# A change to a kernel

A Trainium2 kernel in raw Bass. Each change is traced through the code before it is run; then its result is given, and at the end why.

## The inputs

From the reference program:

~~~python
D_MODEL = 1024
BATCH = 1
SEQ = 512
DEPTH = 2
N_EVEN = (DEPTH + 1) // 2
N_ODD = DEPTH // 2
EPS = 1e-6
RET_HEADS = 4
RET_DK = 64
RET_DV = 128
RET_CHUNK = 128
ROPE_BASE = 10000.0
SB_HEADS = 8
SB_DH = 64
SB_BLOCK = 128
HG_HEADS = 4
HG_DK = 128
HG_DV = 128
HG_CHUNK = 16
LRU_WIDTH = 512
LRU_BLOCKS = 8
LRU_BW = LRU_WIDTH // LRU_BLOCKS
CONV_W = 4
LRU_C = 8.0
RET_QK = RET_HEADS * RET_DK
RET_V = RET_HEADS * RET_DV
SB_W = SB_HEADS * SB_DH
EVEN_SIZES = (RET_QK, RET_QK, RET_V, RET_V, SB_W, SB_W, SB_W, SB_W)
EVEN_IN = sum(EVEN_SIZES)
EVEN_MIX = RET_V + SB_W
HG_KW = HG_HEADS * HG_DK
HG_VW = HG_HEADS * HG_DV
ODD_SIZES = (HG_KW, HG_KW, HG_VW, HG_VW, LRU_WIDTH, LRU_WIDTH)
ODD_IN = sum(ODD_SIZES)
ODD_MIX = HG_VW + LRU_WIDTH
CHUNK = 64
Q_BLOCK = 128
RMS_EPS = 1e-6
LN_EPS = 1e-5
ROPE_THETA = 500000.0
ROPE_FRACTION = 4
DIFF_HEADS = D_MODEL // 256
DIFF_HEAD_DIM = 64
DIFF_WIDTH = DIFF_HEADS * 2 * DIFF_HEAD_DIM
CONV_CHANNELS = D_MODEL - DIFF_WIDTH
def setup_inputs(seed=0):
    out = dict(first_inputs(seed))
    for name, value in second_inputs(seed + 1).items():
        if name != "x":
            out[name + "_2"] = value
    return out
def setup_inputs(seed=0):
    import zlib
    import numpy as np
    out = dict(_drawn_inputs(seed))
    spreads = {}
    factors = {'lru_b_a': 8.0,
     'lru_b_x': 8.0,
     'l0_mix_pre_2': 2.997,
     'l0_mix_post_2': 4.586,
     'l0_lambda_q1_2': 8.0,
     'l0_lambda_k1_2': 2.816,
     'l0_subln_2': 5.475,
     'l0_dw_b_2': 2.994,
     'l0_conv_ln_g_2': 6.013,
     'l0_conv_ln_b_2': 5.709,
     'l0_ffn_pre_2': 4.205,
     'l0_ffn_post_2': 6.075,
     'l1_mix_pre_2': 5.314,
     'l1_mix_post_2': 24.255,
     'l1_a_re_2': 64.0,
     'l1_a_im_2': 27.192,
     'l1_log_dt_2': 30.0,
     'l1_b_re_2': 39.528,
     'l1_b_im_2': 37.12,
     'l1_c_re_2': 38.24,
     'l1_c_im_2': 37.624,
     'l1_b_glu_2': 64.0,
     'l1_q_norm_2': 8.0,
     'l1_kv_norm_2': 7.259,
     'l1_ffn_pre_2': 15.855,
     'l1_ffn_post_2': 33.86}
    for name, (base, spread) in spreads.items():
        noise = np.random.default_rng([zlib.crc32(name.encode()), seed]).standard_normal(out[name].shape)
        drawn = base * np.exp(spread * noise) if base else spread * noise
        out[name] = __import__('jax').numpy.asarray(drawn.astype(out[name].dtype))
    for name, factor in factors.items():
        out[name] = (out[name] * factor).astype(out[name].dtype)
    return out
~~~

## The kernel

This version passes the check below. Parts that the changes do not touch are left out, as marked.

~~~python
from contextlib import ExitStack
import numpy as np
import concourse.bass as bass
from concourse import mybir
from concourse.alu_op_type import AluOpType as ALU
F32 = mybir.dt.float32
F32R = mybir.dt.float32r
U32 = mybir.dt.uint32
ACT = mybir.ActivationFunctionType
AX = mybir.AxisListType.X
MUL, ADD, SUB = ALU.mult, ALU.add, ALU.subtract
EXP_LN, SIGMOID = "natural_log_exp_and_others", "sigmoid_and_others"
T = 512
D = 1024
KT = D // 128
DFF = 2816
FT = DFF // 128
THIRDS = [(0, 8), (8, 15), (15, 22)]
SLOT = 8
# ... lines 20 to 27 stand in the diff
STAGES = ["even", "odd", "diff", "ffn0", "ssm", "ffn1"]
VECS = [
# ... lines 30 to 35 left out
VOFF, NVEC = {}, 0
for _n, _k in VECS:
# ... lines 38 to 43 stand in the diff
    s, t = i[:, None], i[None, :]
    m = {
        "ident": s == t, "ones": np.ones((128, 128)), "tri": -1.0 * (s >= t),
        "negones": -np.ones((128, 128)), "smask": s < t, "sneg": NEG * (s >= t),
# ... lines 48 to 71 left out
    steps = np.broadcast_to(np.concatenate([32 * np.arange(16), np.arange(32)]), (128, 48))
# ... lines 73 to 75 left out
    c = {"mats": mats, "levels": levels, "rope1": rope1, "rope2": rope2, "steps": steps, "dec": dec}
    return {k: np.ascontiguousarray(v, np.float32) for k, v in c.items()}
# ... lines 78 to 83 stand in the diff
    out = []
    for n, g in enumerate(gs):
# ... lines 86 to 100 left out
def closing(nk):
    return groups([("o", d) for d in range(KT)], nk, "oe") + [("on",)]
def steps_even():
    sq, sk = ([(g, j) for j in range(4)] for g in ("sq", "sk"))
    out = opening(sq[0], sq[1]) + [("e", sq[0]), ("e", sq[1])] + groups(sq[2:] + sk, 8, "e")
    out += [("t", "sv", k) for k in range(8)] + [("te", "sv", i) for i in range(4)]
    others = groups([("sg", j) for j in range(4)], 8, "e", "ga", "gb", "gc")
# ... lines 108 to 115 left out
    for h in range(4):
        for i in range(5):
            if i < 4:
                ret.append(("rz", h, i))
            if i:
                ret.append(("rv", h, i - 1))
        ret += [("rn1", h), ("rn2", h), ("rn3", h)]
# ... lines 123 to 134 stand in the diff
    out += group(lx[2], 8, ("bd", 1), ("e", lx[2])) + group(lx[3], 8, ("bd", 2), ("e", lx[3]), ("bd", 3))
    lru = []
# ... lines 137 to 158 left out
def steps_diff():
# ... lines 160 to 167 left out
    values = [[(n, h) for n in ("v1", "v2", "v3") for h in (2 * i, 2 * i + 1)] for i in range(2)]
# ... lines 169 to 232 left out
def weights(stage, g):
    kind, j = g[0], g[-1]
    if stage == "even":
        first = {"rq": 0, "sq": 1536, "sk": 2048, "sg": 3072, "rg": 1024, "rv": 512, "sv": 2560}
        if kind in "op":
# ... lines 238 to 241 left out
        if kind in "op":
# ... lines 243 to 249 left out
        if kind in ("o", "d"):
            return (f"{layer}_w_down_2", THIRDS[g[1] if kind == "d" else 2][0], 128 * j)
        return (f"{layer}_w_{'gate' if kind == 'fg' else 'up'}_2", 0, 128 * j)
    if kind in ("o", "p"):
# ... lines 254 to 256 left out
    if kind in ("un", "ur"):
        return ("l1_w_uq_2", 0, ("n" if kind == "un" else "r", j))
    if kind in ("kn", "vw"):
# ... lines 260 to 263 left out
    for stage in STAGES:
        for step in STEPS[stage]:
# ... lines 266 to 274 left out
ORDER, PLACE = weight_order()
NSLOT = -(-len(ORDER) // SLOT)
ENDS = {at // SLOT: key for key, at in PLACE.items()}
BEGINS = {}
for _key, _at in PLACE.items():
    BEGINS.setdefault(_at // SLOT, _key)
STARTS = {key: s for s, key in BEGINS.items()}
BANKS = {
# ... lines 283 to 290 left out
def bank(stage, g):
    of = BANKS[stage][g[0]]
    return of[g[-1] % len(of)]
class Signal:
    def __init__(self, sem):
        self.sem, self.n, self.at, self.known = sem, 0, {}, False
    def up(self, *name):
        self.n += 1
        self.at[name] = self.n
        return 1
    def __getitem__(self, name):
        name = name if isinstance(name, tuple) else (name,)
        return self.at[name] if self.known else self.at.get(name, 1)
    def restart(self):
        self.n, self.known = 0, True
# ... lines 306 to 314 left out
    def __init__(self, arena, at=0):
        self.arena, self.at = arena, at
# ... lines 317 to 322 left out
def cut(i, n=1):
    return slice(128 * i, 128 * (i + n))
# ... lines 325 to 335 left out
BEFORE = dict(zip(STAGES[1:], STAGES))
# ... lines 337 to 340 left out
def program(nc, io):
    with ExitStack() as ctx:
        def sb(name, shape, dt=F32):
            return ctx.enter_context(nc.sbuf_tensor(name, shape, dt))
        def sem(name):
            return ctx.enter_context(nc.semaphore(name))
        ps = [ctx.enter_context(nc.psum_tensor(f"ps{i}", [128, 512], F32)) for i in range(8)]
        x = sb("x", [128, KT, T])
        def twice(name):
            at = -(-nc.sbuf_base // 32) * 32
            split = sb(name, [128, KT, T], F32R)
            return split, nc.alloc_sbuf_tensor_at(name + "_scratch", [128, KT, T], F32, offset=at)
        (hh, hh_), (hl, hl_), (mh, mh_), (ml, ml_) = (twice(n) for n in ("hh", "hl", "mh", "ml"))
        raw = sb("raw", [128, NRAW, SLOT * 128])
# ... lines 355 to 377 stand in the diff
        used = [8]
# ... lines 379 to 388 left out
        busy = {}
        def claim(e, b):
            if b in busy:
                signal, name = busy.pop(b)
                e.wait_ge(signal.sem, signal[name])
        def tile(stage, step, n=1):
# ... lines 395 to 402 left out
                e.wait_ge(split.sem, split["wl", STARTS[stage, step]])
# ... lines 404 to 410 left out
                e.wait_ge(split.sem, split["wl", STARTS[stage, step]])
# ... lines 412 to 419 left out
        def pe_norms(e, stage, step):
            s, kind = S[stage], step[0]
            pe, dve, act = s.pe, s.dve, s.act
            if kind == "sq":
                k = step[1]
                if k == 0:
# ... lines 426 to 431 stand in the diff
            elif kind == "rs":
                e.wait_ge(act.sem, act["rb_pre"])
                for i in range(4):
                    p = e.transpose(ps[7][:, cut(i)], rb_pre[:, cut(i)], M("ident"))
                p.then_inc(pe.sem, pe.up("rcol"))
                busy[7] = (dve, ("rcol",))
            elif kind == "on":
                claim(e, 7)
                e.wait_ge(dve.sem, dve["acc", KT - 2])
                e.matmul(ps[7][:], M("ones"), acc, start=True, stop=False)
                e.wait_ge(act.sem, act["oe", KT - 1])
                e.matmul(ps[7][:], M("ones"), sqr[(KT - 1) % 2], start=False, stop=True).then_inc(pe.sem, pe.up("on"))
                busy[7] = (act, ("rb_post_ln",))
# ... lines 445 to 450 stand in the diff
            if kind == "hi":
                k = step[1]
                if stage == "even":
# ... lines 454 to 456 left out
                e.activation(hh[:, k, :], x[:, k, :], ACT.Copy, scale=V(PRE[stage], k)).then_inc(act.sem, act.up("hi", k))
                if k >= 2:
                    e.wait_ge(pe.sem, pe["sq", k - 2])
                e.activation(sqr[k % 2], x[:, k, :], ACT.Square).then_inc(act.sem, act.up("square", k))
            elif kind == "rs":
                e.wait_ge(pe.sem, pe["sq", KT - 1])
# ... lines 463 to 485 left out
        def update(e, stage, dve, d, last=""):
# ... lines 487 to 532 left out
        cv = Carve(arena)
        e_rope, e_dec = cv(2, T), cv(4, T)
        oret = cv(4, T)
        sk, sv = cv(4, T), cv(4, T)
        rqk = [cv(T) for _ in range(4)]
        e_tmp = [cv(T) for _ in range(4)]
        spb, wb = [cv(1280) for _ in range(2)], [cv(T) for _ in range(2)]
        gt = [cv(T), cv(T)]
        rv, sq = mh_[:, 0:4, :], mh_[:, 4:8, :]
# ... lines 542 to 551 left out
        def pe_even(e):
            s = S["even"]
            pe, dve, act = s.pe, s.dve, s.act
            for step in STEPS["even"]:
# ... lines 556 to 589 left out
                elif kind == "rv":
                    _, h, i = step
                    if i == 0:
                        claim(e, 7)
                        e.wait_ge(act.sem, act["te", "rv", 3])
                    e.wait_ge(dve.sem, dve["rz", h, i])
                    e.matmul(ps[7][:, 128 * i:T], rv[:, i, cut(h)], scores(h, i)[:, 0:T - 128 * i], start=(i == 0),
                             stop=(i == 3)).then_inc(pe.sem, pe.up(*step))
                elif kind == "rn2":
                    h = step[1]
# ... lines 600 to 634 stand in the diff
                    pe_norms(e, "even", step)
        def dve_even(e):
            s = S["even"]
            pe, dve, act = s.pe, s.dve, s.act
            e.wait_ge(s_vec, 16)
            for step in STEPS["even"]:
                kind = step[0]
                if kind == "e":
                    g = step[1]
                    of, j, p = g[0], g[1], ps[bank("even", g)][:]
# ... lines 645 to 666 left out
                    e.wait_ge(pe.sem, pe["ra", j])
# ... lines 668 to 678 left out
                        e.wait_ge(pe.sem, pe["rv", h, i - 2])
                    elif h >= 2:
                        e.wait_ge(dve.sem, dve["rn3", h - 2])
                    e.wait_ge(pe.sem, pe["rz", h, i])
                    e.tensor_tensor(scores(h, i)[:, 0:n], ps[2 + i % 2][:, 0:n], e_dec[:, h, 0:n], MUL).then_inc(
                        dve.sem, dve.up("rz", h, i))
# ... lines 685 to 699 left out
                elif kind == "gx":
                    j = step[1]
                    e.wait_ge(dve.sem, dve["gated", ("rg", j)])
                    e.wait_ge(dve.sem, dve["rn3", j])
# ... lines 704 to 717 stand in the diff
                        e.wait_ge(dve.sem, dve["softplus", lane, j, n])
                        e.tensor_tensor(sp[:, 0:128], sp[:, 0:128], M("smask"), MUL).then_inc(
# ... lines 720 to 726 stand in the diff
                    e.tensor_tensor(ml[:, 4 + j, :], mixed_at(4 + j), mh[:, 4 + j, :].bitcast(F32), SUB).then_inc(
                        dve.sem, dve.up("mixed", 4 + j))
                else:
                    dve_norms(e, "even", step, 4)
        def act_even(e):
            s = S["even"]
            pe, dve, act = s.pe, s.dve, s.act
# ... lines 734 to 739 stand in the diff
                    if of == "sv" and i == 0:
                        e.wait_ge(dve.sem, dve["rcol"])
                    e.wait_ge(pe.sem, pe["t", of, 7])
                    e.activation((rv if of == "rv" else sv)[:, i, :], ps[i][:], ACT.Copy, scale=rcol[:, i:i + 1]).then_inc(
                        act.sem, act.up(*step))
                elif kind == "rn1":
                    h = step[1]
                    e.wait_ge(pe.sem, pe["rv", h, 3])
                    e.activation(oret[:, h, :], ps[7][:], ACT.Copy).then_inc(act.sem, act.up("rn_copy", h))
# ... lines 749 to 751 left out
                    e.wait_ge(pe.sem, pe["rn2", h])
# ... lines 753 to 756 left out
                elif kind == "ga":
                    g = step[1]
                    t, n = gt[gate_nr(g) % 2], gate_nr(g)
                    if n >= 2:
                        before = (("sg", "rg")[(n - 2) // 4], (n - 2) % 4)
# ... lines 762 to 768 left out
                elif kind == "gb":
# ... lines 770 to 772 left out
                    e.activation(t, t, ACT.Exp).then_inc(act.sem, act.up("gate_exp", g))
                elif kind == "gx":
                    j = step[1]
                    if j == 0:
                        e.wait_ge(pe.sem, pe["rv", 3, 3])
                    e.wait_ge(dve.sem, dve["mix", j])
                    e.activation(mh[:, j, :], mixed_at(j), ACT.Copy).then_inc(act.sem, act.up("mix", j))
                elif kind == "pe":
# ... lines 781 to 812 stand in the diff
                    e.activation(mh[:, 4 + j, :], mixed_at(4 + j), ACT.Copy).then_inc(act.sem, act.up("mix", 4 + j))
                else:
                    act_norms(e, "even", step)
        cv = Carve(arena)
        OG, levels = cv(4, T), cv(len(LEVELS), 128)
# ... lines 818 to 824 stand in the diff
        dgs, offs = [cv(T) for _ in range(4)], [cv(768) for _ in range(4)]
        a4 = lx[:, :, PAD:]
# ... lines 827 to 841 left out
        def pe_odd(e):
            s = S["odd"]
            pe, dve, act, pool = s.pe, s.dve, s.act, s.pool
            for step in STEPS["odd"]:
# ... lines 846 to 876 left out
                    e.wait_ge(dve.sem, dve["summed", h, 3])
# ... lines 878 to 909 left out
                elif kind == "hv":
                    h, at = step[1], 0
# ... lines 912 to 915 left out
                    for st in range(4):
                        v, n = v4[:, st, cut(h)], T - 128 * (st + 1)
                        p = e.matmul(ps[b][:, cut(st)], v, dgs[h][:, cut(st)], start=(st == 0), stop=True, skip_group_check=True)
                        if n:
                            p = e.matmul(ps[b][:, T - n:T], v, offs[h][:, at:at + n], start=(st == 0), stop=True,
                                         skip_group_check=True)
# ... lines 922 to 930 left out
        def dve_odd(e):
            s = S["odd"]
            pe, dve, act, pool = s.pe, s.dve, s.act, s.pool
            for step in STEPS["odd"]:
                kind = step[0]
                if kind == "e":
                    g = step[1]
                    of, j, p = g[0], g[1], ps[bank("odd", g)][:]
# ... lines 939 to 1039 left out
                        e.wait_ge(dve.sem, dve["summed", j - 2, 3])
# ... lines 1041 to 1049 left out
                    e.wait_ge(act.sem, act["softplus", j])
# ... lines 1051 to 1056 left out
                            dve.sem, dve.up("summed", j, i))
# ... lines 1058 to 1062 left out
                    e.tensor_tensor(fours(dgs[h]), fours(ps[2 + h][:]), mask4(M("ident")), MUL).then_inc(dve.sem, dve.up("h0", h))
# ... lines 1064 to 1071 left out
                        e.wait_ge(dve.sem, dve["summed", h, 3])
# ... lines 1073 to 1097 left out
                elif kind == "hn3":
# ... lines 1099 to 1106 left out
                    e.tensor_tensor(ml[:, h, :], q, mh[:, h, :].bitcast(F32), SUB).then_inc(dve.sem, dve.up("mixed", h))
                else:
                    dve_norms(e, "odd", step, 4)
        def act_odd(e):
# ... lines 1111 to 1116 stand in the diff
                    if i == 0:
                        e.wait_ge(dve.sem, dve["rcol"])
                    e.wait_ge(pe.sem, pe["t", "hv", 7])
                    e.activation(v4[:, i, :], ps[i][:], ACT.Copy, scale=rcol[:, i:i + 1]).then_inc(act.sem, act.up(*step))
                elif kind == "bd" and step[1] == 0:
                    e.activation(e_, lam, ACT.Abs).then_inc(act.sem, act.up("lam_abs"))
                    e.wait_ge(act.sem, act["lam_abs"])
                    e.activation(e_, e_, ACT.Exp, scale=-1.0).then_inc(act.sem, act.up("lam_exp"))
                    e.wait_ge(dve.sem, dve["lb_shifted"])
                    e.activation(lb, lb, ACT.Exp).then_inc(act.sem, act.up("lb_exp"))
# ... lines 1127 to 1132 left out
                elif kind == "e" and step[1][0] in ("gl", "gg"):
                    g = step[1]
                    before = gate_before(g)
# ... lines 1136 to 1139 left out
                elif kind == "lm":
                    _, j, i = step
                    e.wait_ge(pe.sem, pe["lm", j, i])
                    e.activation((rr, ig)[i][:, j, :], ps[4 + (2 * j + i) % 4][:], ACT.Sigmoid, scale=1.0,
                                 bias=V(("ba", "bx")[i], j)).then_inc(act.sem, act.up("lm", j, i))
# ... lines 1145 to 1185 left out
                    e.activation(a, a, ACT.Ln, scale=1.0, bias=C(1.0)).then_inc(act.sem, act.up("softplus", j))
# ... lines 1187 to 1191 left out
                    e.activation(hh_[:, g[1], :], ps[bank("odd", g)][:], ACT.Copy).then_inc(act.sem, act.up("e", g))
# ... lines 1193 to 1234 left out
        def pool_odd(e, step):
# ... lines 1236 to 1246 left out
            elif kind == "hd":
# ... lines 1248 to 1250 left out
                if lev % 2:
# ... lines 1252 to 1254 left out
                    e.wait_ge(dve.sem, dve["summed", h, 3])
                    e.tensor_tensor(g, c, mid, SUB).then_inc(pool.sem, pool.up("from_middle", h, lev))
# ... lines 1257 to 1262 left out
        cv = Carve(arena)
        d_rope = cv(2, T)
# ... lines 1265 to 1271 stand in the diff
        d_col = [little(4) for _ in range(4)]
        def unit(n):
# ... lines 1274 to 1283 left out
        def pe_diff(e):
            s = S["diff"]
            pe, dve, act = s.pe, s.dve, s.act
            for step in STEPS["diff"]:
# ... lines 1288 to 1305 left out
                elif kind == "ra":
# ... lines 1307 to 1309 left out
                    e.matmul(ps[6][:], M("P2"), rotating(g)[1], start=True, stop=True).then_inc(pe.sem, pe.up("ra", g))
                    busy[6] = (dve, ("ra_sin", g))
                elif kind == "lb":
                    claim(e, 6)
                    e.wait_ge(dve.sem, dve["lq"])
                    e.matmul(ps[6][:, 0:2], M("ones"), lq[:, 0:2], start=True, stop=True).then_inc(pe.sem, pe.up("lb"))
                    busy[6] = (act, ("lb",))
                elif kind == "r1":
# ... lines 1318 to 1328 stand in the diff
                    n = step[1]
                    h, qt, w = unit(n)
                    claim(e, 7)
# ... lines 1332 to 1340 left out
                    e.wait_ge(act.sem, act["te", "dv", 3])
# ... lines 1342 to 1355 left out
                        e.wait_ge(dve.sem, dve["cv", j, 30])
                        p = e.matmul(ps[4][:], M("ones"), yb[:, j, :], start=(j == 0), stop=(j == 3))
                    p.then_inc(pe.sem, pe.up("sum"))
# ... lines 1359 to 1368 left out
        def dve_diff(e):
            s = S["diff"]
            pe, dve, act, pool = s.pe, s.dve, s.act, s.pool
            for step in STEPS["diff"]:
                kind = step[0]
                if kind == "e":
                    g = step[1]
                    of, j, p = g[0], g[1], ps[bank("diff", g)][:]
# ... lines 1377 to 1385 left out
                    else:
                        before = rotating_before(g)
# ... lines 1388 to 1400 left out
                    e.wait_ge(pe.sem, pe["ra", g])
# ... lines 1402 to 1420 left out
                        e.wait_ge(dve.sem, dve["cv", j, q - 1])
# ... lines 1422 to 1427 left out
                        e.wait_ge(pe.sem, pe["r1", n, c])
# ... lines 1429 to 1451 left out
                    e.wait_ge(pe.sem, pe["sum"])
# ... lines 1453 to 1455 left out
                elif kind == "fn":
# ... lines 1457 to 1468 left out
                    elif n == 3:
# ... lines 1470 to 1472 left out
                        e.tensor_tensor(ml[:, 4 + j, :], yj, mh[:, 4 + j, :].bitcast(F32), SUB).then_inc(
                            dve.sem, dve.up("mixed", 4 + j))
                else:
                    dve_norms(e, "diff", step, 8)
        def act_diff(e):
# ... lines 1478 to 1483 stand in the diff
                    if g[1] == 0:
# ... lines 1485 to 1488 left out
                elif kind == "te":
                    _, of, i = step
                    e.wait_ge(dve.sem, dve["rcol"])
                    e.wait_ge(pe.sem, pe["t", of, 7])
                    e.activation(dv4[:, i, :], ps[i][:], ACT.Copy, scale=rcol[:, i:i + 1]).then_inc(act.sem, act.up(*step))
# ... lines 1494 to 1570 left out
        cv = Carve(arena)
# ... lines 1572 to 1597 left out
        def dve_ffn(e, stage):
            s = S[stage]
            pe, dve, act = s.pe, s.dve, s.act
            for step in STEPS[stage]:
# ... lines 1602 to 1616 left out
                elif kind == "e3":
# ... lines 1618 to 1620 left out
                    e.tensor_tensor(ml[:, i, :], f_up[f % 2], mh[:, i, :].bitcast(F32), SUB).then_inc(dve.sem, dve.up("mixed", f))
# ... lines 1622 to 1628 left out
                    dve_norms(e, stage, step, THIRDS[2][1] - THIRDS[2][0])
        def act_ffn(e, stage):
# ... lines 1631 to 1636 stand in the diff
                    if f == 0:
                        e.preload_act_table_set(SIGMOID)
                    e.wait_ge(dve.sem, dve["e", ("fg", f)])
                    e.activation(f_sig[f % 2], f_gate[f % 2], ACT.Sigmoid).then_inc(act.sem, act.up("sigmoid", f))
                elif kind == "e3":
                    f = step[1]
                    t, a, _ = third_of(f)
                    if f == a and t:
                        of = THIRDS[t - 1]
                        e.wait_ge(pe.sem, pe["w", ("d", t - 1, KT - 1), of[1] - of[0] - 1])
# ... lines 1647 to 1650 left out
                elif kind == "de" and step[1][1] == 0:
# ... lines 1652 to 1654 left out
                    e.activation(y[:, g[2], :], ps[bank(stage, g)][:], ACT.Copy).then_inc(act.sem, act.up("e", g))
                else:
                    act_norms(e, stage, step)
        cv = Carve(arena)
# ... lines 1659 to 1661 left out
        kr, z, su = cv(T), cv(2, T), cv(2, T)
        c2 = cv(2, 8 * 32)
# ... lines 1664 to 1670 stand in the diff
            sets[1][3][:, 2 * i:2 * i + 2, :].rearrange("p a b -> p (a b)") for i in range(2)]
        s_rt = [nrm[:, 2, :], nrm[:, 3, :]]
# ... lines 1673 to 1677 left out
        angle_at, beside = [spare[8:10], spare[10:12], spare[12:14]], spare[14]
# ... lines 1679 to 1686 left out
        def pe_ssm(e):
            s = S["ssm"]
            pe, dve, act, pool = s.pe, s.dve, s.act, s.pool
            for step in STEPS["ssm"]:
# ... lines 1691 to 1697 left out
                elif kind == "w":
                    _, g, k = step
                    of, b = g[0], bank("ssm", g)
# ... lines 1701 to 1728 left out
                        e.wait_ge(split.sem, split["wl", STARTS["ssm", step]])
                    a, l = tile("ssm", step)
# ... lines 1731 to 1759 left out
                elif kind == "r1":
                    n = step[1]
                    h, qt, w = unit(n)
                    g, lane, b = h // 2, h % 2, 2 + n % 2
# ... lines 1764 to 1766 left out
                    e.wait_ge(dve.sem, dve["q_rotated", g])
                    if n == 0:
# ... lines 1769 to 1775 stand in the diff
                    h, qt, w = unit(n)
                    claim(e, 4)
# ... lines 1778 to 1917 left out
        def dve_ssm(e):
            s = S["ssm"]
            pe, dve, act, pool = s.pe, s.dve, s.act, s.pool
            for step in STEPS["ssm"]:
                kind = step[0]
                if kind == "e" and step[1][0] in ("cq", "ckv", "kr", "su"):
                    g = step[1]
                    of, j = g
                    to = {"cq": cq[:, j, :], "ckv": ckv, "kr": kraw, "su": su[:, j, :]}[of]
                    e.wait_ge(pe.sem, pe["w", g, 7])
                    e.tensor_tensor(to, ps[bank("ssm", g)][:], rb_pre, MUL).then_inc(dve.sem, dve.up("e", g))
# ... lines 1929 to 1974 left out
                    e.wait_ge(pe.sem, pe["r1", n])
# ... lines 1976 to 2045 left out
                    e.wait_ge(act.sem, act["z_ln", j])
# ... lines 2047 to 2056 left out
                elif kind == "ze":
                    j = step[1]
                    e.wait_ge(act.sem, act["ze", j])
                    e.tensor_tensor(s_pt[j], s_pt[j], z[:, j, :], MUL).then_inc(dve.sem, dve.up("mix", j))
                    e.wait_ge(act.sem, act["mix", j])
                    e.tensor_tensor(ml[:, j, :], s_pt[j], mh[:, j, :].bitcast(F32), SUB).then_inc(dve.sem, dve.up("mixed", j))
                else:
                    dve_norms(e, "ssm", step, 2)
        def act_ssm(e):
# ... lines 2066 to 2071 stand in the diff
                    b = j % 2 if of == "vw" else bank("ssm", g)
                    qn, _, kn, v2 = sets[(j if of == "ur" else j // 2) % 2]
                    if g == ("un", 4):
                        e.wait_ge(pe.sem, pe["v1", 3])
                    if of == "un":
                        e.wait_ge(pe.sem, pe["w", g, 1])
                        e.activation(qn[:, j % 2, :], ps[b][:], ACT.Copy).then_inc(act.sem, act.up("e", g))
# ... lines 2079 to 2156 left out
                    e.activation(w6, w5, ACT.Abs).then_inc(act.sem, act.up("z_abs", j))
                    e.wait_ge(act.sem, act["z_abs", j])
                    e.activation(w6, w6, ACT.Exp, scale=-1.0).then_inc(act.sem, act.up("z_exp", j))
                    e.wait_ge(act.sem, act["z_exp", j])
                    e.activation(w6, w6, ACT.Ln, scale=1.0, bias=C(1.0)).then_inc(act.sem, act.up("z_ln", j))
# ... lines 2162 to 2173 left out
                    e.activation(y[:, g[1], :], ps[bank("ssm", g)][:], ACT.Copy).then_inc(act.sem, act.up("e", g))
# ... lines 2175 to 2187 left out
        def pool_ssm(e, step):
            s = S["ssm"]
            pe, dve, act, pool = s.pe, s.dve, s.act, s.pool
            if step[0] == "an":
                i = step[1]
                c_, s_ = angle_at[i % 3]
                def high(v):
                    return v[:, i, 0:16].rearrange("p (a o) -> p a o", o=1).to_broadcast([128, 16, 32])
                def low(v):
# ... lines 2197 to 2222 left out
        def vector_program(e):
            for j, v in enumerate((1e-6, 1e-5, 1.0)):
                e.memset(small[:, j:j + 1], v).then_inc(consts.sem, consts.up("set", j))
# ... lines 2226 to 2230 left out
            dve_ffn(e, "ffn1")
            for d in range(KT):
# ... lines 2233 to 2238 stand in the diff
            act_ffn(e, "ffn0")
# ... lines 2240 to 2253 stand in the diff
            for stage in STAGES:
                for step in STEPS[stage]:
                    if (stage, step) in STARTS and 0 < STARTS[stage, step] <= NSLOT - NHL:
# ... lines 2257 to 2265 left out
                e.wait_ge(split.sem, split["wl", n - NRAW])
            e.dma_start(raw[:, n % NRAW, :], io["w"][n]).then_inc(s_raw[n % NRAW], 16)
        def load_aux(e, name, to, of=None):
            e.dma_start(to, io[of or name]).then_inc(s_aux[name], 16)
        def sync_program(e):
# ... lines 2271 to 2279 left out
            at = NRAW
            for stage in STAGES:
                if stage in ("odd", "diff", "ssm"):
                    before = S[BEFORE[stage]]
# ... lines 2284 to 2406 left out
~~~

## The check

Each version is built for the chip and then run in the instruction-level simulator with its race detector on. The run must end, and the outputs must be finite and agree with the reference within bounds. A version can fail by a data race, a semaphore race, a deadlock, NaN or inf, wrong values, a read of memory that it has not written, or a refusal by the build. The simulator fills memory that was never written with NaN and refuses most reads of bytes that still belong to an earlier tile.

## Change 1, to the kernel above

~~~diff
--- before.py
+++ after.py
@@ -20,8 +20,8 @@
 NRAW = 3
 NHL = 3
 EPS = 1e-6
-NEG = -1e30
-AW = 18640
+NEG = -2.0 ** 100
+AW = 18000
 WS = 384
 PAD = 4
 CW = 30
@@ -38,6 +38,7 @@
     VOFF[_n] = NVEC
     NVEC += _k
 MATS = ["ident", "ones", "tri", "negones", "smask", "sneg", "cneg", "P1", "P2"]
+EXACT = ["ident", "sneg", "cneg", "tri", "negones"]
 LEVELS = ["L1", "L2", "L4", "L8", "L16", "L32", "L64"]
 def constants():
     i = np.arange(128)
@@ -78,6 +79,17 @@
 def merge(*lists):
     at = [((i + 0.5) / len(x), n, i, s) for n, x in enumerate(lists) for i, s in enumerate(x)]
     return [v[3] for v in sorted(at, key=lambda v: v[:3])]
+LONG = {"w": 0.69, "t": 2.8, "ra": 0.9, "rz": 0.6, "rv": 0.6, "rn2": 0.9}
+def beside(steps, bursts, *apart):
+    scale = sum(LONG.get(s[0], 0) for s in steps) / sum(apart[n % len(apart)] for n in range(len(bursts)))
+    out, now, due, todo = [], 0.0, 0.0, list(bursts)
+    for s in steps:
+        while todo and now >= due:
+            due += scale * apart[(len(bursts) - len(todo)) % len(apart)]
+            out += todo.pop(0)
+        out.append(s)
+        now += LONG.get(s[0], 0)
+    return out + sum(todo, [])
 def group(g, nk, *then):
     return [("w", g, k) for k in range(nk)] + list(then)
 def groups(gs, nk, *kinds):
@@ -123,12 +135,12 @@
     others += merge(groups([("rg", j) for j in range(4)], 8, "e", "ga", "gb", "gc"), ret)
     others += [("gx", j) for j in range(4)]
     part = groups([("p", d) for d in range(KT)], 4, "pe")
-    stick = []
+    stick, before = [], []
     for j in range(4):
-        for i in range(6):
-            stick += [("st", lane, j, i) for lane in range(2)]
-        stick += [("sf", j)]
-    return out + merge(others + part[:-10], stick) + part[-10:] + closing(4)
+        for n in (3, 2, 1, 0):
+            stick += [[("sz", j, n)] + before, [("ss", j, n)]]
+            before = [("sp", j, n)] + ([] if n else [("sf", j)])
+    return out + beside(others + part[:-10], stick, 5.4, 2.7) + before + part[-10:] + closing(4)
 def steps_odd():
     lx = [("lx", j) for j in range(4)]
     out = opening(lx[0], lx[1]) + [("e", lx[0]), ("e", lx[1]), ("bd", 0)]
@@ -355,23 +367,26 @@
         wh, wl = sb("wh", [128, NHL, SLOT * 128], F32R), sb("wl", [128, NHL, SLOT * 128], F32R)
         vec = sb("vec", [128, NVEC])
         mats = sb("mats", [128, len(MATS), 128])
+        mats_exact = sb("mats_exact", [128, len(EXACT), 128], F32R)
         small = sb("small", [128, 320])
         nrm = sb("nrm", [128, 6, T])
         arena = sb("arena", [128, AW])
         S = {name: Stage(sem, name) for name in STAGES}
         s_raw = [sem(f"weights_landed{i}") for i in range(NRAW)]
-        split = Signal(sem("weights_split"))
+        rounded, split = Signal(sem("weights_rounded")), Signal(sem("weights_split"))
         s_vec, s_mats = sem("vec_landed"), sem("mats_landed")
         s_x = [sem(f"x{k}_landed") for k in range(KT)]
         aux = ("rope1", "dec", "lw", "levels", "rope2", "rope1b", "steps", "bb", "cc")
         s_aux = {n: sem(f"{n}_landed") for n in aux}
         s_out = [sem(f"out{k}_stored") for k in range(KT)]
         consts = Signal(sem("constants_set"))
-        every = [split, consts] + [v for st in S.values() for v in (st.pe, st.dve, st.act, st.pool)]
+        every = [rounded, split, consts] + [v for st in S.values() for v in (st.pe, st.dve, st.act, st.pool)]
         def V(name, i=0, n=1):
             return vec[:, VOFF[name] + i:VOFF[name] + i + n]
         def M(name):
             return mats[:, MATS.index(name), :]
+        def R(name):
+            return mats_exact[:, EXACT.index(name), :]
         def C(v):
             i = (1e-6, 1e-5, 1.0).index(v)
             return small[:, i:i + 1]
@@ -426,6 +441,7 @@
                     claim(e, 7)
                     if stage == "even":
                         e.wait_ge(s_mats, 16)
+                        e.wait_ge(consts.sem, consts[EXACT[-1]])
                 e.wait_ge(act.sem, act["square", k])
                 e.matmul(ps[7][:], M("ones"), sqr[k % 2], start=(k == 0), stop=(k == KT - 1)).then_inc(
                     pe.sem, pe.up("sq", k))
@@ -445,6 +461,15 @@
             else:
                 return False
             return True
+        def round_slot(e, n):
+            e.wait_ge(s_raw[n % NRAW], 16 * (n // NRAW + 1))
+            if n >= NHL:
+                stage, step = ENDS[n - NHL]
+                e.wait_ge(S[stage].pe.sem, S[stage].pe[step])
+            e.activation(wh[:, n % NHL, :], raw[:, n % NRAW, :], ACT.Copy).then_inc(rounded.sem, rounded.up(n))
+        def round_ahead(e, stage, step):
+            if (stage, step) in STARTS and 0 < STARTS[stage, step] <= NSLOT - NHL:
+                round_slot(e, STARTS[stage, step] + NHL - 1)
         def act_norms(e, stage, step):
             s, kind = S[stage], step[0]
             pe, dve, act = s.pe, s.dve, s.act
@@ -600,35 +625,39 @@
                     e.wait_ge(act.sem, act["rn_square", h])
                     e.matmul(ps[7][:], M("ones"), scores(h, 1), start=True, stop=True).then_inc(pe.sem, pe.up("rn2", h))
                     busy[7] = (act, ("rn_ln", h))
-                elif kind == "st":
-                    _, lane, j, i = step
-                    h, r, zb = 2 * j + lane, slice(64 * lane, 64 * lane + 64), 4 + lane
-                    if i >= 2:
-                        n = 5 - i
-                        if i == 2 and lane == 0:
-                            claim(e, 6)
-                        e.wait_ge(act.sem, act["weights", lane, j, n])
-                        e.matmul(ps[6][r, 128 * n:T], sv[:, n, 64 * h:64 * h + 64], wb[lane][:, 0:T - 128 * n], start=(n == 3),
-                                 stop=(n == 0), skip_group_check=True).then_inc(pe.sem, pe.up("valued", lane, j, n))
-                    if 1 <= i < 5:
-                        n = 4 - i
-                        z, sp = ps[zb][:, 0:T - 128 * n], spb[lane]
+                elif kind == "sz":
+                    _, j, n = step
+                    if j == 0 and n == 3:
+                        e.wait_ge(dve.sem, dve["e", ("sk", 3)])
+                        e.wait_ge(act.sem, act["te", "sv", 3])
+                    claim(e, 4)
+                    claim(e, 5)
+                    for lane in range(2):
+                        r = slice(64 * lane, 64 * lane + 64)
+                        e.matmul(ps[4 + lane][:, 0:T - 128 * n], sk[r, j, cut(n)], sq[r, j, 128 * n:T], start=True,
+                                 stop=True).then_inc(pe.sem, pe.up("z", lane, j, n))
+                elif kind == "ss":
+                    _, j, n = step
+                    for lane in range(2):
+                        z, sp = ps[4 + lane][:, 0:T - 128 * n], spb[lane]
                         e.wait_ge(dve.sem, dve["masked", lane, j, n])
                         e.matmul(z, M("tri"), sp[:, OFF[n]:OFF[n] + T - 128 * n], start=False, stop=False, skip_group_check=True)
                         for n2 in range(n + 1, 4):
                             e.matmul(z[:, 128 * (n2 - n):], M("negones"), sp[:, OFF[n2]:OFF[n2] + T - 128 * n2], start=False,
                                      stop=False, skip_group_check=True)
-                        e.matmul(z[:, 0:128], M("ident"), M("sneg"), start=False, stop=True, skip_group_check=True).then_inc(
+                        e.matmul(z[:, 0:128], R("ident"), R("sneg"), start=False, stop=True, skip_group_check=True).then_inc(
                             pe.sem, pe.up("summed", lane, j, n))
-                        busy[zb] = (act, ("weights", lane, j, n))
-                    if i < 4:
-                        n = 3 - i
-                        claim(e, zb)
-                        if i == 0 and j == 0 and lane == 0:
-                            e.wait_ge(dve.sem, dve["e", ("sk", 3)])
-                            e.wait_ge(act.sem, act["te", "sv", 3])
-                        e.matmul(ps[zb][:, 0:T - 128 * n], sk[r, j, cut(n)], sq[r, j, 128 * n:T], start=True, stop=True).then_inc(
-                            pe.sem, pe.up("z", lane, j, n))
+                        busy[4 + lane] = (act, ("weights", lane, j, n))
+                elif kind == "sp":
+                    _, j, n = step
+                    if n == 3:
+                        claim(e, 6)
+                    e.wait_ge(act.sem, act["weights", 1, j, n])
+                    for lane in range(2):
+                        h, r = 2 * j + lane, slice(64 * lane, 64 * lane + 64)
+                        p = e.matmul(ps[6][r, 128 * n:T], sv[:, n, 64 * h:64 * h + 64], wb[lane][:, 0:T - 128 * n],
+                                     start=(n == 3), stop=(n == 0), skip_group_check=True)
+                    p.then_inc(pe.sem, pe.up("valued", j, n))
                 elif kind == "sf":
                     busy[6] = (dve, ("sf", step[1]))
                 else:
@@ -704,14 +733,13 @@
                     e.tensor_tensor(mixed_at(j), mixed_at(j), oret[:, j, :], MUL).then_inc(dve.sem, dve.up("mix", j))
                     e.wait_ge(act.sem, act["mix", j])
                     e.tensor_tensor(ml[:, j, :], mixed_at(j), mh[:, j, :].bitcast(F32), SUB).then_inc(dve.sem, dve.up("mixed", j))
-                elif kind == "st":
-                    _, lane, j, i = step
-                    if i < 4:
-                        n = 3 - i
-                        w = T - 128 * n
+                elif kind == "sz":
+                    _, j, n = step
+                    w = T - 128 * n
+                    if j and n == 3:
+                        e.wait_ge(pe.sem, pe["summed", 1, j - 1, 0])
+                    for lane in range(2):
                         sp, tmp = spb[lane][:, OFF[n]:OFF[n] + w], nrm[:, 2 + lane, 0:w]
-                        if j and i == 0:
-                            e.wait_ge(pe.sem, pe["summed", lane, j - 1, 0])
                         e.wait_ge(act.sem, act["z_ln", lane, j, n])
                         e.scalar_tensor_tensor(out=sp, in0=ps[4 + lane][:, 0:w], scalar=0.0, in1=tmp, op0=ALU.max,
                                                op1=ADD).then_inc(dve.sem, dve.up("softplus", lane, j, n))
@@ -720,7 +748,7 @@
                             dve.sem, dve.up("masked", lane, j, n))
                 elif kind == "sf":
                     j = step[1]
-                    e.wait_ge(pe.sem, pe["valued", 1, j, 0])
+                    e.wait_ge(pe.sem, pe["valued", j, 0])
                     e.wait_ge(dve.sem, dve["gated", ("sg", j)])
                     e.tensor_tensor(mixed_at(4 + j), ps[6][:], mixed_at(4 + j), MUL).then_inc(dve.sem, dve.up("sf", j))
                     e.wait_ge(act.sem, act["mix", 4 + j])
@@ -734,6 +762,7 @@
             e.wait_ge(s_vec, 16)
             e.preload_act_table_set(EXP_LN)
             for step in STEPS["even"]:
+                round_ahead(e, "even", step)
                 kind = step[0]
                 if kind == "te":
                     _, of, i = step
@@ -781,32 +810,35 @@
                     g = step[1]
                     e.wait_ge(pe.sem, pe["w", g, 3])
                     e.activation(hh_[:, g[1], :], ps[bank("even", g)][:], ACT.Copy).then_inc(act.sem, act.up("e", g))
-                elif kind == "st":
-                    _, lane, j, i = step
-                    if 1 <= i < 5:
-                        n = 4 - i
-                        w = T - 128 * n
-                        if n < 3:
-                            e.wait_ge(pe.sem, pe["valued", lane, j, n + 1])
-                        elif j:
-                            e.wait_ge(pe.sem, pe["valued", lane, j - 1, 0])
+                elif kind == "sz":
+                    _, j, n = step
+                    w = T - 128 * n
+                    t = [nrm[:, 2 + lane, 0:w] for lane in range(2)]
+                    if n < 3:
+                        e.wait_ge(dve.sem, dve["softplus", 1, j, n + 1])
+                    elif j:
+                        e.wait_ge(dve.sem, dve["softplus", 1, j - 1, 0])
+                    for lane in range(2):
+                        e.wait_ge(pe.sem, pe["z", lane, j, n])
+                        e.activation(t[lane], ps[4 + lane][:, 0:w], ACT.Abs).then_inc(act.sem, act.up("z_abs", lane, j, n))
+                    for lane in range(2):
+                        e.wait_ge(act.sem, act["z_abs", lane, j, n])
+                        e.activation(t[lane], t[lane], ACT.Exp, scale=-1.0).then_inc(act.sem, act.up("z_exp", lane, j, n))
+                    for lane in range(2):
+                        e.wait_ge(act.sem, act["z_exp", lane, j, n])
+                        e.activation(t[lane], t[lane], ACT.Ln, scale=1.0, bias=C(1.0)).then_inc(
+                            act.sem, act.up("z_ln", lane, j, n))
+                elif kind == "ss":
+                    _, j, n = step
+                    w = T - 128 * n
+                    if n < 3:
+                        e.wait_ge(pe.sem, pe["valued", j, n + 1])
+                    elif j:
+                        e.wait_ge(pe.sem, pe["valued", j - 1, 0])
+                    for lane in range(2):
                         e.wait_ge(pe.sem, pe["summed", lane, j, n])
                         e.activation(wb[lane][:, 0:w], ps[4 + lane][:, 0:w], ACT.Exp).then_inc(
                             act.sem, act.up("weights", lane, j, n))
-                    if i < 4:
-                        n = 3 - i
-                        w = T - 128 * n
-                        t = nrm[:, 2 + lane, 0:w]
-                        if i:
-                            e.wait_ge(dve.sem, dve["softplus", lane, j, n + 1])
-                        elif j:
-                            e.wait_ge(dve.sem, dve["softplus", lane, j - 1, 0])
-                        e.wait_ge(pe.sem, pe["z", lane, j, n])
-                        e.activation(t, ps[4 + lane][:, 0:w], ACT.Abs).then_inc(act.sem, act.up("z_abs", lane, j, n))
-                        e.wait_ge(act.sem, act["z_abs", lane, j, n])
-                        e.activation(t, t, ACT.Exp, scale=-1.0).then_inc(act.sem, act.up("z_exp", lane, j, n))
-                        e.wait_ge(act.sem, act["z_exp", lane, j, n])
-                        e.activation(t, t, ACT.Ln, scale=1.0, bias=C(1.0)).then_inc(act.sem, act.up("z_ln", lane, j, n))
                 elif kind == "sf":
                     j = step[1]
                     e.wait_ge(dve.sem, dve["sf", j])
@@ -818,7 +850,7 @@
         v4, q4 = cv(4, T), cv(4, T)
         o_mark = cv.at
         GL, lw = cv(4, T), cv(2 * 4, 128).rearrange("p (q a) b -> p q a b", q=2)
-        lx, xc = cv(4, T + PAD), cv(4, T)
+        lx, xc = cv(4, T + PAD), ml_[:, 4:8, :]
         rr, ig = cv(4, T), cv(4, T)
         cv = Carve(arena, o_mark)
         k4, c4 = cv(4, T), cv(4, T)
@@ -1111,6 +1143,7 @@
             s = S["odd"]
             pe, dve, act, pool = s.pe, s.dve, s.act, s.pool
             for step in STEPS["odd"]:
+                round_ahead(e, "odd", step)
                 kind = step[0]
                 if kind == "te":
                     _, of, i = step
@@ -1265,7 +1298,7 @@
         du, yb = cv(4, T + CW), cv(4, T)
         dq4, dk4, dv4 = cv(4, T), cv(4, T), cv(4, T)
         d_wt = [cv(1664), cv(1664)]
-        lnt = cv(T)
+        lnt = nrm[:, 5, :]
         d_tmp = [cv(T) for _ in range(4)]
         d_gt = [cv(T) for _ in range(2)]
         lq, lam2, nlam, sub = little(4), little(2), little(1), little(1)
@@ -1318,11 +1351,13 @@
                     n = step[1]
                     h, qt, w = unit(n)
                     e.wait_ge(dve.sem, dve["rotated", ("dk", h)])
+                    claim(e, 4)
+                    claim(e, 5)
                     for c in range(2):
                         r = slice(64 * c, 64 * c + 64)
-                        claim(e, 4 + c)
                         e.matmul(ps[4 + c][:, 0:w], dq4[r, h, 128 * qt:w], dk4[r, h, 0:w], start=True, stop=False)
-                        e.matmul(ps[4 + c][:, w - 128:w], M("ident"), M("cneg"), start=False, stop=True).then_inc(
+                    for c in range(2):
+                        e.matmul(ps[4 + c][:, w - 128:w], R("ident"), R("cneg"), start=False, stop=True).then_inc(
                             pe.sem, pe.up("r1", n, c))
                         busy[4 + c] = (act, ("r2", n, c))
                 elif kind == "r4":
@@ -1478,6 +1513,7 @@
             s = S["diff"]
             pe, dve, act, pool = s.pe, s.dve, s.act, s.pool
             for step in STEPS["diff"]:
+                round_ahead(e, "diff", step)
                 kind = step[0]
                 if kind == "e" and step[1][0] == "ub":
                     g = step[1]
@@ -1631,6 +1667,7 @@
             s = S[stage]
             pe, dve, act = s.pe, s.dve, s.act
             for step in STEPS[stage]:
+                round_ahead(e, stage, step)
                 kind = step[0]
                 if kind == "e1":
                     f = step[1]
@@ -1664,7 +1701,7 @@
         cre, cim = (c2[:, i, :].rearrange("p (a b) -> p a b", a=8) for i in range(2))
         tabc, tabs = cv(8, 48), cv(8, 48)
         sets = [(cv(2, T), cv(T), cv(2, T), cv(4, 256)) for _ in range(2)]
-        s_pt = [cv(T) for _ in range(4)]
+        s_pt = [cv(T), nrm[:, 5, :], cv(T), cv(T)]
         s_wt = [cv(1664), cv(1664)]
         cq, ckv, kraw = sets[1][0], sets[1][1], s_pt[3]
         s_tmp = [sets[1][2][:, 0, :], sets[1][2][:, 1, :]] + [
@@ -1769,7 +1806,7 @@
                         e.wait_ge(dve.sem, dve["k_rotated"])
                     e.matmul(ps[b][:, 0:w], qn[:, lane, 128 * qt:w], kn[:, lane, 0:w], start=True, stop=False)
                     e.matmul(ps[b][:, 0:w], qr[r, 128 * qt:w], kr[r, 0:w], start=False, stop=False)
-                    e.matmul(ps[b][:, w - 128:w], M("ident"), M("cneg"), start=False, stop=True).then_inc(pe.sem, pe.up("r1", n))
+                    e.matmul(ps[b][:, w - 128:w], R("ident"), R("cneg"), start=False, stop=True).then_inc(pe.sem, pe.up("r1", n))
                     busy[b] = (act, ("r2", n))
                 elif kind == "r4":
                     n = step[1]
@@ -2066,6 +2103,7 @@
             s = S["ssm"]
             pe, dve, act, pool = s.pe, s.dve, s.act, s.pool
             for step in STEPS["ssm"]:
+                round_ahead(e, "ssm", step)
                 kind = step[0]
                 if kind == "e" and step[1][0] in ("un", "ur", "kn", "vw"):
                     of, j = g = step[1]
@@ -2233,6 +2271,11 @@
                 update(e, "ffn1", S["ffn1"].dve, d, "last_")
         def scalar_program(e):
             e.wait_ge(consts.sem, consts["set", 2])
+            for n in range(NHL):
+                round_slot(e, n)
+            e.wait_ge(s_mats, 16)
+            for name in EXACT:
+                e.activation(R(name), M(name), ACT.Copy).then_inc(consts.sem, consts.up(name))
             act_even(e)
             act_odd(e)
             act_diff(e)
@@ -2240,14 +2283,9 @@
             act_ssm(e)
             act_ffn(e, "ffn1")
         def split_slot(e, n):
-            e.wait_ge(s_raw[n % NRAW], 16 * (n // NRAW + 1))
-            if n >= NHL:
-                stage, step = ENDS[n - NHL]
-                e.wait_ge(S[stage].pe.sem, S[stage].pe[step])
-            high, low, of = wh[:, n % NHL, :], wl[:, n % NHL, :], raw[:, n % NRAW, :]
-            e.tensor_scalar(high, of, 1.0, 0.0, MUL, ADD).then_inc(split.sem, split.up("wh", n))
-            e.wait_ge(split.sem, split["wh", n])
-            e.tensor_tensor(low, of, high.bitcast(F32), SUB).then_inc(split.sem, split.up("wl", n))
+            e.wait_ge(rounded.sem, rounded[n])
+            e.tensor_tensor(wl[:, n % NHL, :], raw[:, n % NRAW, :], wh[:, n % NHL, :].bitcast(F32), SUB).then_inc(
+                split.sem, split.up("wl", n))
         def pool_program(e):
             for n in range(NHL):
                 split_slot(e, n)
~~~

### Trace

1. The hunks, in order.
- `NEG` becomes -2^100; `AW` drops from 18640 to 18000.
- `EXACT` names five masks; `LONG` and `beside` interleave the attention bursts.
- `steps_even`: `st` splits into `sz`, `ss`, `sp`; `sp` and `sf` are delayed into the next burst.
- New `mats_exact` (F32R), signal `rounded`, helper `R`.
- PE waits on `consts[EXACT[-1]]` at the first `sq` of "even".
- `round_slot`, `round_ahead`: ACT now writes `wh`.
- `pe_even`, `dve_even`, `act_even`: banks 4, 5, 6, `spb`, `wb`, `nrm[:, 2:4]`, key `valued` loses its lane.
- `xc` moves to `ml_[:, 4:8, :]`; `lnt` and `s_pt[1]` move to `nrm[:, 5, :]`.
- `r1` of "diff" is regrouped; `r1` of "diff" and "ssm" use `R`.
- `round_ahead` enters each ACT loop; `scalar_program` gets a preamble; `split_slot` keeps only the subtraction.

2. Semaphore `consts`. `vector_program` runs `e.memset(...).then_inc(consts.sem, consts.up("set", j))`, values 1, 2, 3. ACT now also increments it, five times. Can a wait be met by the other engine's increments? ACT first does `e.wait_ge(consts.sem, consts["set", 2])`, so its increments come only after the count is 3, assuming the vector program is traced first. They give 4 to 8. PE waits for 8, which needs all eight increments whatever the order. Lines 2226 to 2230 are left out and may hold further `consts` use. On the printed lines the count is unambiguous.

3. `mats_exact`. Writer: `e.activation(R(name), M(name), ACT.Copy)` after `e.wait_ge(s_mats, 16)`. First reader: `R("ident"), R("sneg")` in `ss`, on PE after the wait of step 2. Output dtype F32R from ACT has the same form as `e.activation(hh[:, k, :], ...)`. Both matmul operands are F32R, and the output starts at partition 0 with 128 partitions. -2^100 has one mantissa bit, so rounding keeps it exact and finite; `Exp` of it gives 0. The wait on `consts` orders this access.

4. Weight slots. `round_slot(n)` waits `s_raw[n % 3] >= 16*(n//3+1)`; n=0,1,2 wait 16, n=3 waits 32 on `s_raw[0]`. For n≥3 it waits for `pe[ENDS[n-3]]`. `round_ahead` at the step that starts slot s rounds s+2, so it waits on `ENDS[s-1]`, a step before the current one in `ORDER`. Can PE reach it without later ACT work? PE waits at that earlier step refer to ACT work of steps placed earlier, and Pool's `wl` for slot s-1 needs `rounded[s-1]`, issued two starts earlier. The DMA of slot s+2 waits `split["wl", s-1]`, also earlier. Last trip: s = NSLOT-3 rounds NSLOT-1. No cycle appears, provided Pool and SP reach those points independently; lines 2257 to 2265 and 2284 onward are left out.

5. Removed waits of `split_slot`. Pool writes `wl[:, n%3]` and reads `raw`, `wh` after `rounded[n]`, whose increment follows ACT's waits on the DMA and on PE. ACT's write to `wh[n%3]` against Pool's read for n-3: PE waited `split["wl", ...]` before using slot n-3, and ACT waits on PE's `ENDS[n-3]`. The raw reload waits `split["wl", n-3]`, which follows ACT's read. Each removed wait returns through the chain.

6. Step order. Bursts for j=0: [sz3], [ss3], [sz2, sp3], [ss2], [sz1, sp2], [ss1], [sz0, sp1], [ss0]; j=1 opens with [sz(1,3), sp(0,0), sf0]. The last `before`, [sp(3,0), sf3], follows `beside`. The first burst is emitted at now=0, after `te sv`. Are waits pointing backward? ACT `ss n` waits `valued(j, n+1)`, issued in the burst before. DVE `sf j` waits its own `gated ("sg", j)`: `sf0` is burst 8 of 32, a quarter of the scaled time, `sf1` at half, `sf2` at three quarters. The `sg` groups head `others`; lines 108 to 115 are left out, but four groups of 0.69×8 = 5.5 each finish early against a total that also holds `rg`, `ret` and most of `part`. With rg 22, sg 22, ret about 8, part about 18 the total exceeds 70, so `sf0` lands at 17.5 or later, past `gc` of sg0.

7. Banks 4 and 5. `sz` does `claim(e, 4)`, `claim(e, 5)`, which wait on `weights(lane, j, n+1)`. The two matmuls use row tiles 0 and 64; the Trainium skill, page "PSUM — Partial Sum Buffer", forbids different row tiles on one bank at once. They write banks 4 and 5 separately. In `ss` the full-array matmul into bank 4 waits `dve["masked", 0, j, n]`, after the `z` matmul completed, after ACT's `Abs` read (through `z_ln`) and after DVE's read. ACT's `Exp` waits `summed`. No two engines meet in a bank.

8. Bank 6. `sp` with n=3 claims bank 6, set by `sf` of j-1, which precedes it in the list. It waits only `weights(1, j, n)`; lane 0's activation is earlier in ACT's strict FIFO queue with the same counter, so the count includes it. Lane 0 writes partitions 0–63, lane 1 64–127: distinct quadrants, so `start=(n == 3)` of lane 1 leaves lane 0's bits. n=3 writes columns 384–511; n=2 overwrites 256–383 and adds on 384–511. One increment on the last matmul suffices because matmuls complete in program order (the Trainium skill, "TensorE: Matmul & The Clock Gate"). Does another bank-6 user fall between `sp3` and `sp0`? `BANKS` is left out; `rz` uses 2, 3 and `rv` uses 7.

9. Buffers `nrm[:, 2+lane]`, `spb`, `wb`. ACT `sz` waits `softplus(1, j, n+1)`, covering both lanes' reads. DVE `sz` at n=3 waits `summed(1, j-1, 0)`, after all reads of `spb`; for n<3 it writes a fresh `OFF[n]` range. ACT rewrites `wb` after `valued`. Every `Exp` and `Ln` waits on its producer.

10. "diff" `r1`. Order: start matmul bank 4 (rows 0–63), bank 5 (rows 64–127), then mask matmuls into 4 and 5. The mask matmul followed the score matmul in one bank before too; now one more matmul sits between. Bank 5's start clears only bank 5.

11. Arena. Even stage: 1024+2048+2048+4096+2048+2048+2560+1024+1024 = 17920 ≤ 18000. Odd: 2048+896+4096 = 7040, plus 2048+1024+2064+4096 = 16272; second carve 7040+4096+2048+3072 = 16256. Diff: 1024+2168+2048+6144+3328+2048+1024 = 17784. Ssm: part of the carve is left out; the printed part sums to 2560+512+768+7168+1536+3328 = 15872. SBUF: `mats_exact` adds 5×128×4 = 2560 bytes, the arena loses 640×4 = 2560; net zero.

12. Aliases. `xc` in `ml_[:, 4:8]` shares bytes with `ml[:, 4+j]`, read by PE in the closing of "even" and written again in "odd". `lnt` and `s_pt[1]` share `nrm[:, 5]`, which may be a norm buffer; `s_pt[1]` is used until `ze`, and "ssm" closes with DVE and ACT norm work. The definitions of `rb_pre`, `sqr`, `acc` and the `xc` lines are left out, so the printed code neither closes nor proves a hazard here.

13. Weighing. No printed line gives a certain fault. The riskiest visible access is ACT's rewrite of `wh[:, n % NHL, :]`, closed by `e.wait_ge(S[stage].pe.sem, S[stage].pe[step])` on `ENDS[n - NHL]`. The remaining risks, in order, are an unordered or stale access through the aliases of step 12, then a deadlock in the new step order. The forecast is a pass, with moderate confidence.

Verdict before the run: it passes the check (chance of passing: 62 in 100).

### Result

The version passed the check. It also gave the right result on a Trainium2 chip.

## Why change 1 passed

A near version read memory that it had not written, or went out of bounds:

~~~text
RuntimeError: Attempt to read data for sbuf tensor mats_exact_53 (id: 20) accessed memory that's potentially conflicting with
  - mats (line 355, 
~~~

From that version to this one:

~~~diff
--- before.py
+++ after.py
@@ -22,5 +22,5 @@
 EPS = 1e-6
 NEG = -2.0 ** 100
-AW = 18640
+AW = 18000
 WS = 384
 PAD = 4
@@ -39,4 +39,5 @@
     NVEC += _k
 MATS = ["ident", "ones", "tri", "negones", "smask", "sneg", "cneg", "P1", "P2"]
+EXACT = ["ident", "sneg", "cneg", "tri", "negones"]
 LEVELS = ["L1", "L2", "L4", "L8", "L16", "L32", "L64"]
 def constants():
@@ -366,7 +367,6 @@
         wh, wl = sb("wh", [128, NHL, SLOT * 128], F32R), sb("wl", [128, NHL, SLOT * 128], F32R)
         vec = sb("vec", [128, NVEC])
-        at = -(-nc.sbuf_base // 32) * 32
         mats = sb("mats", [128, len(MATS), 128])
-        mats_exact = nc.alloc_sbuf_tensor_at("mats_exact", [128, len(MATS), 128], F32R, offset=at)
+        mats_exact = sb("mats_exact", [128, len(EXACT), 128], F32R)
         small = sb("small", [128, 320])
         nrm = sb("nrm", [128, 6, T])
@@ -387,5 +387,5 @@
             return mats[:, MATS.index(name), :]
         def R(name):
-            return mats_exact[:, MATS.index(name), :]
+            return mats_exact[:, EXACT.index(name), :]
         def C(v):
             i = (1e-6, 1e-5, 1.0).index(v)
@@ -442,4 +442,5 @@
                     if stage == "even":
                         e.wait_ge(s_mats, 16)
+                        e.wait_ge(consts.sem, consts[EXACT[-1]])
                 e.wait_ge(act.sem, act["square", k])
                 e.matmul(ps[7][:], M("ones"), sqr[k % 2], start=(k == 0), stop=(k == KT - 1)).then_inc(
@@ -850,5 +851,5 @@
         o_mark = cv.at
         GL, lw = cv(4, T), cv(2 * 4, 128).rearrange("p (q a) b -> p q a b", q=2)
-        lx, xc = cv(4, T + PAD), cv(4, T)
+        lx, xc = cv(4, T + PAD), ml_[:, 4:8, :]
         rr, ig = cv(4, T), cv(4, T)
         cv = Carve(arena, o_mark)
@@ -1298,5 +1299,5 @@
         dq4, dk4, dv4 = cv(4, T), cv(4, T), cv(4, T)
         d_wt = [cv(1664), cv(1664)]
-        lnt = cv(T)
+        lnt = nrm[:, 5, :]
         d_tmp = [cv(T) for _ in range(4)]
         d_gt = [cv(T) for _ in range(2)]
@@ -1701,5 +1702,5 @@
         tabc, tabs = cv(8, 48), cv(8, 48)
         sets = [(cv(2, T), cv(T), cv(2, T), cv(4, 256)) for _ in range(2)]
-        s_pt = [cv(T) for _ in range(4)]
+        s_pt = [cv(T), nrm[:, 5, :], cv(T), cv(T)]
         s_wt = [cv(1664), cv(1664)]
         cq, ckv, kraw = sets[1][0], sets[1][1], s_pt[3]
@@ -2273,4 +2274,7 @@
             for n in range(NHL):
                 round_slot(e, n)
+            e.wait_ge(s_mats, 16)
+            for name in EXACT:
+                e.activation(R(name), M(name), ACT.Copy).then_inc(consts.sem, consts.up(name))
             act_even(e)
             act_odd(e)
~~~

The most exposed new read was `R("ident"), R("sneg")` in `ss`, with `R("cneg")` in the `r1` steps.

The deciding rule is the check's, seen in the message: most reads under one tensor's name of bytes last written under another's are refused.

The near version placed `mats_exact` on the bytes of `mats` with `nc.alloc_sbuf_tensor_at("mats_exact", ..., offset=at)`, and no printed line wrote it under that name. The read was refused as conflicting with `mats`. The printed part of the message names no instruction; the first reader, in `ss`, is likely. Whether that alias would harm a chip run is not run.

This version allocates `sb("mats_exact", [128, len(EXACT), 128], F32R)` and fills it with `e.activation(R(name), M(name), ACT.Copy)` after `e.wait_ge(s_mats, 16)`. PE passes `e.wait_ge(consts.sem, consts[EXACT[-1]])` before any `R` read. ACT increments `consts` only after `consts["set", 2]`, and on the printed lines the value 8 needs all 3 + 5 increments.

`twice` aliases tensors in the same way in the passing kernel. What likely protects it is that each name is written before it is read, as `e.activation(hh_[:, g[1], :], ...)` writes `hh_` under its own name; the reads are left out.

The trace in hindsight. Step 3 decided it, naming the writer of `mats_exact` and PE's wait; step 13 ranked `wh` above it.

Step 6, "ret about 8", is false: the printed steps give 4 × (4×0.6 + 4×0.6 + 0.9) = 22.8. `sf0` lands later still, so the conclusion stands. Step 4, "issued two starts earlier", holds only if counted from the start of slot s-1: that slot is rounded at the start of s-3, three starts before s.

Steps 2, 4, 6, 8, 11 and 12 rested on left-out lines; step 3 took F32R output as legal by analogy with `hh`. The pass clears step 12's aliases and the deadlock doubt for the simulator; the chip run shows a right result, not ordering on every schedule.

To carry over. When a change gives existing SBUF bytes a second name, find the instruction that writes them under the new name and the wait that orders it before the first read; for most reads, a load under the old name does not satisfy the simulator.
